# A change to a kernel

A Trainium2 kernel in Tile for eight cores. Each change is traced through the code before it is run; then its result is given, and at the end why.

## The inputs

From the reference program:

~~~python
D_MODEL = 2048
BATCH = 1
SEQ = 256
DEPTH = 1
HEAD_DIM = 128
ATTN_WIDTH = D_MODEL // 2
N_ATTN_HEADS = ATTN_WIDTH // HEAD_DIM
CONV_WIDTH = D_MODEL - ATTN_WIDTH
CONV_K = 3
IN_WIDTH = 3 * ATTN_WIDTH + 3 * CONV_WIDTH
D_FF = ((8 * D_MODEL // 3 + 255) // 256) * 256
N_MOD = 9
Q_BLOCK = 128
FFN_RES = 0.5
EPS = 1e-6
kernel_name = "hymba_stickbreak_shortconv_macaron_adaln"
_drawn_inputs = setup_float32
def setup_float32(seed: int = 0) -> dict:
    key = jax.random.key(0)
    ks = jax.random.split(key, 13)
    f32 = jnp.float32
    def nrm(k, shape, scale):
        return jax.random.normal(k, shape, f32) * scale
    return {
        "x": nrm(ks[0], (BATCH, SEQ, D_MODEL), 1.0),
        "c": nrm(ks[1], (BATCH, D_MODEL), 1.0),
        "w_ada": nrm(ks[2], (DEPTH, D_MODEL, N_MOD * D_MODEL), 0.5 * D_MODEL ** -0.5),
        "b_ada": nrm(ks[3], (DEPTH, N_MOD * D_MODEL), 0.02),
        "w1_gu": nrm(ks[4], (DEPTH, D_MODEL, 2 * D_FF), D_MODEL ** -0.5),
        "w1_down": nrm(ks[5], (DEPTH, D_FF, D_MODEL), D_FF ** -0.5),
        "w_in": nrm(ks[6], (DEPTH, D_MODEL, IN_WIDTH), D_MODEL ** -0.5),
        "q_norm_w": 1.0 + nrm(ks[7], (DEPTH, HEAD_DIM), 0.02),
        "k_norm_w": 1.0 + nrm(ks[8], (DEPTH, HEAD_DIM), 0.02),
        "conv_w": nrm(ks[9], (DEPTH, CONV_K, CONV_WIDTH), CONV_K ** -0.5),
        "w_out": nrm(ks[10], (DEPTH, D_MODEL, D_MODEL), D_MODEL ** -0.5),
        "w2_gu": nrm(ks[11], (DEPTH, D_MODEL, 2 * D_FF), D_MODEL ** -0.5),
        "w2_down": nrm(ks[12], (DEPTH, D_FF, D_MODEL), D_FF ** -0.5),
    }
def setup_float32(seed=0):
    import zlib
    import numpy as np
    out = dict(_drawn_inputs(seed))
    spreads = {}
    factors = {'q_norm_w': 28.813, 'k_norm_w': 25.244}
    for name, (base, spread) in spreads.items():
        noise = np.random.default_rng([zlib.crc32(name.encode()), seed]).standard_normal(out[name].shape)
        drawn = base * np.exp(spread * noise) if base else spread * noise
        out[name] = __import__('jax').numpy.asarray(drawn.astype(out[name].dtype))
    for name, factor in factors.items():
        out[name] = (out[name] * factor).astype(out[name].dtype)
    return out
def setup_inputs():
    return {k: jnp.asarray(v).astype(jnp.bfloat16) for k, v in setup_float32(0).items()}
~~~

## The kernel

This version passes the check below.

~~~python
from concourse import mybir, bass
from concourse.libnrt import PhysicalAddress, get_dma_mask_from_physical, logical_to_physical_core_id
from concourse.kernels.custom_comms.operand import DstId, remote_transfer
BF = mybir.dt.bfloat16
F32 = mybir.dt.float32
ACT = mybir.ActivationFunctionType
ALU = mybir.AluOpType
ET = mybir.EngineType
EPS = 1e-6
D = 2048
FF = 704
QUEUE = 800000
def input_shard_spec():
    ax = ("core_a", "core_b", "hbm")
    return {"w1_down": (None, ax, None), "w2_down": (None, ax, None), "w_in": (None, None, "core_a")}
def kernel(tc, ins, outs):
    nc = tc.nc
    out = outs[0]
    pid = None
    issued = []
    def sync(a, b):
        tc.add_manual_dep(a.ins, b.ins.name, mybir.DependencyInfo(mybir.DependencyClass.Sync, mybir.DependencyReason.DATA), reason="order")
    def dma(out, in_, after=None):
        i = nc.sync.dma_start(out=out, in_=in_)
        if after is not None:
            sync(i, after)
        size = max(out.nbytes(), 1 << 12)
        ahead = 0
        for j, n in reversed(issued):
            ahead += n
            if ahead > QUEUE:
                sync(i, j)
                break
        issued.append((i, size))
        return i
    v, s, g, pe = nc.vector, nc.scalar, nc.gpsimd, nc.tensor
    with tc.sbuf_pool(name="sb", bufs=1) as sb, tc.psum_pool(name="pp", bufs=8) as pp:
        def ps(cols=512, dt=F32):
            return pp.tile([128, cols], dt, name="ps", tag="ps")
        def T(shape, dt, name, **kw):
            return sb.tile(shape, dt, name=name, **kw)
        r_ss = [T([128, 8, 2], F32, "r_ss0")]
        r_md = T([128, 8, 4], F32, "r_md")
        bufU = [T([128, 2048], BF, f"bufU{h}") for h in range(2)]
        bufP = [T([128, 2048], BF, f"bufP{h}") for h in range(2)]
        bufH = [T([128, 2080], BF, f"bufH{h}") for h in range(2)]
        view = lambda b, f: b[:, 0:8 * f].rearrange("p (r f) -> p r f", r=8)
        r_fin = [view(bufU[i], 256) for i in range(2)]
        r_a1 = [view(bufP[h], 256) for h in range(2)]
        r_a2 = r_a1
        r_mx = r_a1
        r_h2 = [view(bufH[h], 260 - 2 * h) for h in range(2)]
        r_h3 = [view(bufH[h], 258 + 2 * h) for h in range(2)]
        r_ss = [r[:] for r in r_ss]
        recvs = r_ss + [r_md[:]] + [b[:] for b in bufU + bufP + bufH]
        w_gu = T([128, 16, 2, FF], BF, "w_gu")
        w_mx = T([128, 16, 128], BF, "w_mx")
        w_dn = T([128, 6, D], BF, "w_dn")
        xf = T([128, 16, 768], BF, "xf", tag="w_in")[:].rearrange("p a b -> p (a b)")[:, 0:2 * D].rearrange("p (h n) -> p h n", h=2)
        w_out = T([128, 16, 256], BF, "w_out")
        ada = {}
        ORDER = [1, 0, 2, 4, 3, 5, 7, 6, 8]
        brow = T([128, 256], BF, "brow")
        xin = T([128, 2, 256], BF, "xin")
        cin = T([128, 16], BF, "cin")
        cw = T([128, 2, 3], BF, "cw")
        sel = T([128, 8], F32, "sel")
        isat = T([128, 1], F32, "isat")
        qkw = T([128, 2], BF, "qkw")
        def load_ada(k, parts=range(4), after=None):
            m = ORDER[k]
            if parts[0] == 0:
                ada[k] = T([128, 16, 256], BF, f"ada{k}", tag=f"ada{k % 3}")
            for a in parts:
                dma(out=ada[k][:, 4 * a:4 * a + 4, :], in_=ins["w_ada"][0].rearrange("(p k) n -> p k n", k=16)[:, 4 * a:4 * a + 4, bass.ds(pid * 256 + D * m, 256)], after=after if a == parts[0] else None)
        def load_gu(w, pairs=range(8), after=None, small=(), gate=(0, 1)):
            gv = w.rearrange("(k p) n -> p k n", p=128)
            todo = list(small)
            for q in pairs:
                for hf in range(2):
                    dma(out=w_gu[:, 2 * q:2 * q + 2, hf, :], in_=gv[:, 2 * q:2 * q + 2, bass.ds(pid * FF + 5632 * hf, FF)], after=after if (q, hf) == gate else None)
                    if todo:
                        todo.pop(0)()
        def load_x(q):
            dma(out=xf[:, :, 512 * q:512 * q + 512], in_=ins["x"][0].rearrange("(h p) n -> p h n", p=128)[:, :, 512 * q:512 * q + 512])
        def mix_gu():
            for q in range(2):
                for hf in range(2):
                    v.tensor_copy(w_mx[:, 8 * q:8 * q + 8, 64 * hf:64 * hf + 64], w_gu[:, 8 * q:8 * q + 8, hf, 640:704])
        def load_dn(w, c0=0):
            for c in range(c0, 5):
                for e in range(2):
                    dma(out=w_dn[:, c, 1024 * e:1024 * e + 1024], in_=w[128 * c:128 * c + 128, 1024 * e:1024 * e + 1024])
            dma(out=w_dn[64:128, 5, :], in_=w[640:704, :])
        def load_cw(a):
            dma(out=cw[:, a, :], in_=ins["conv_w"][0].rearrange("k n -> n k")[bass.ds((pid & 3) * 256 + 128 * a, 128), :])
        small = [
            lambda: load_x(1),
            lambda: None,
            lambda: None,
            lambda: load_x(2),
            lambda: load_cw(0),
            lambda: load_x(3),
            lambda: load_cw(1),
            lambda: dma(out=qkw[:, 0:1], in_=ins["q_norm_w"].rearrange("o n -> n o")),
            lambda: dma(out=qkw[:, 1:2], in_=ins["k_norm_w"].rearrange("o n -> n o")),
            lambda: dma(out=isat[:], in_=sel[:, bass.ds(pid, 1)]),
        ]
        v.memset(brow[:], 0.0)
        v.memset(sel[:, 0:4], 1.0)
        v.memset(sel[:, 4:8], 0.0)
        v.memset(w_dn[0:64, 5, :], 0.0)
        s.dma_start(out=xf[:, :, 0:512], in_=ins["x"][0].rearrange("(h p) n -> p h n", p=128)[:, :, 0:512])
        s.dma_start(out=cin[:], in_=ins["c"][0].rearrange("(p k) -> p k", k=16))
        pid = nc.sync.partition_id()
        dma(out=xin[:], in_=ins["x"][0].rearrange("(h p) n -> p h n", p=128)[:, :, bass.ds(pid * 256, 256)])
        load_ada(0)
        dma(out=brow[0:9, :], in_=ins["b_ada"][0].rearrange("(m n) -> m n", m=9)[:, bass.ds(pid * 256, 256)])
        load_ada(1)
        def load_in(w_in, parts, after=None):
            inv = ins["w_in"][0].rearrange("(k p) n -> p k n", p=128)
            for j in parts:
                ty, a = j // 4, j % 4
                dma(out=w_in[:, 4 * a:4 * a + 4, 256 * ty:256 * ty + 256], in_=inv[:, 4 * a:4 * a + 4, bass.ds((pid & 3) * 256 + 1024 * ty, 256)], after=after if j == parts[0] else None)
        def load_out():
            for a in range(4):
                dma(out=w_out[:, 4 * a:4 * a + 4, :], in_=ins["w_out"][0].rearrange("(k p) n -> p k n", p=128)[:, 4 * a:4 * a + 4, bass.ds(pid * 256, 256)])
        ident = T([128, 128], BF, "ident")
        identF = T([128, 128], F32, "identF")
        oneD = T([128, 128], BF, "oneD")
        onesF = T([128, 128], F32, "onesF")
        ones1 = T([128, 1], BF, "ones1")
        nhalf = T([128, 4], F32, "nhalf")
        maskM = T([128, 128], BF, "maskM")
        zer = T([128, 257], F32, "zer")
        s.preload_act_table(ACT.Silu)
        g.memset(identF[:], 0.0)
        g.affine_select(out=identF[:], in_=identF[:], compare_op=ALU.not_equal, fill=1.0, base=0, pattern=[[-1, 128]], channel_multiplier=1)
        g.memset(maskM[:], 0.0)
        g.affine_select(out=maskM[:], in_=maskM[:], compare_op=ALU.is_gt, fill=-1e30, base=0, pattern=[[-1, 128]], channel_multiplier=1)
        v.tensor_copy(ident[:], identF[:])
        v.memset(onesF[:], 1.0)
        v.memset(ones1[:], 1.0)
        v.memset(oneD[:], 1.0 / 128)
        v.memset(nhalf[:], -0.5)
        v.memset(zer[:], 0.0)
        v.memset(zer[:, 0:1], 1.0)
        with tc.collective(replica_groups=[list(range(8))], shared_outs=recvs, sems=24) as cc:
            semi = [0]
            def bcast(dst, src, a2a=False):
                sem = cc.sems[semi[0]]
                semi[0] += 1
                kw = dict(rearrange="R p S f -> S p R f") if a2a else dict(repeat="R p f -> S p R f")
                n = cc.remote_dma_broadcast_einops(dst, src[:], remote_sem=sem, **kw)
                return lambda: cc.wait_inc(sem, n, acquire=[dst])
            def to0(dsts, srcs, last=False):
                *sems, done = cc.sems[semi[0]:semi[0] + len(srcs) + 1]
                semi[0] += len(srcs) + 1
                for arm in tc.SwitchCoreId([ET.Pool]):
                    rank = arm.logical % 8
                    p0 = logical_to_physical_core_id(arm.logical - rank, arm.node_id_4, trn_type="TRN2")
                    free = get_dma_mask_from_physical(int(arm) % 128, p0)
                    mask = sum(1 << e for e in [e for e in range(16) if free >> e & 1][:8])
                    pa = PhysicalAddress.from_phys(p0)
                    for dst, src, sem in zip(dsts, srcs, sems):
                        cc.remote_dma_fused([remote_transfer(dst_ids=[DstId(rid=pa.rid, pnc=pa.pnc)], dma_engine_mask=mask, remote_sem=sem.sem, src=src, dst=dst[:, rank, :])], local_sem=done)
                    if rank == 0:
                        for dst, sem in zip(dsts, sems):
                            cc.wait_inc(sem, 64, acquire=[dst])
                    cc.wait_inc(done, 8 * len(srcs), acquire_for_writing=srcs, block_collective=last)
            with tc.manual_schedule(engines={ET.PE, ET.SP, ET.Activation, ET.DVE, ET.Pool}):
                body(nc, tc, ins, out, locals())
def body(nc, tc, ins, out, L):
    v, s, g, pe = nc.vector, nc.scalar, nc.gpsimd, nc.tensor
    T, ps, bcast, to0 = L["T"], L["ps"], L["bcast"], L["to0"]
    ident, identF, oneD, onesF, ones1, nhalf, maskM, zer = (L[k] for k in ("ident", "identF", "oneD", "onesF", "ones1", "nhalf", "maskM", "zer"))
    w_gu, w_mx, w_dn, xf, w_out, ada, ORDER, brow = (L[k] for k in ("w_gu", "w_mx", "w_dn", "xf", "w_out", "ada", "ORDER", "brow"))
    xin, cin, cw, qkw, isat = (L[k] for k in ("xin", "cin", "cw", "qkw", "isat"))
    r_ss, r_md, r_a1, r_h2, r_mx, r_h3, r_a2, r_fin = (L[k] for k in ("r_ss", "r_md", "r_a1", "r_h2", "r_mx", "r_h3", "r_a2", "r_fin"))
    mm = pe.matmul
    load_ada, load_in, load_out, load_gu, load_dn, small, bufU, sync = (L[k] for k in ("load_ada", "load_in", "load_out", "load_gu", "load_dn", "small", "bufU", "sync"))
    mix_gu = L["mix_gu"]
    cact = T([128, 16], BF, "cact")
    s.activation(cact[:], cin[:], ACT.Silu)
    def warm(n):
        p = ps()
        for _ in range(n):
            mm(p[:], lhsT=oneD[:], rhs=oneD[:].unsqueeze(1).to_broadcast([128, 4, 128]), start=True, stop=True)
    mod = {}
    mp = {}
    def mods(k, t=None, kks=range(16), w=1):
        m = ORDER[k]
        if kks[0] == 0:
            mp[k] = ps(2 * w)
        p = mp[k]
        for kk in kks:
            for i in range(2):
                last = mm(p[:, w * i:w * i + w], lhsT=ada[k][:, kk, 128 * i:128 * i + 128], rhs=cact[:, kk:kk + 1].to_broadcast([128, w]), start=(kk == 0 and i == 0), stop=False, skip_group_check=True)
        if kks[-1] < 15:
            return last
        for i in range(2):
            last = mm(p[:, w * i:w * i + w], lhsT=brow[:, 128 * i:128 * i + 128], rhs=ident[:, m:m + 1].to_broadcast([128, w]), start=False, stop=True, skip_group_check=True)
        if t is None:
            t = mod[m] = T([128, 2], F32, f"mod{m}")[:]
        pv = p[:, 0::w]
        if m in (1, 4, 7):
            v.tensor_scalar(t, pv, 1.0, None, ALU.add)
        elif m in (2, 8):
            v.tensor_scalar(t, pv, 0.5, None, ALU.mult)
        else:
            v.tensor_copy(t, pv)
        return last
    X0 = T([128, 2, 256], F32, "X0", tag="Xa")
    X1 = T([128, 2, 256], F32, "X1")
    pt = ps(512, BF)
    for i in range(2):
        for h in range(2):
            pe.transpose(pt[:, 256 * i + 128 * h:256 * i + 128 * h + 128], xin[:, h, 128 * i:128 * i + 128], ident[:])
    v.tensor_copy(X0[:].rearrange("p i t -> p (i t)"), pt[:])
    def ssq_sq(k, X, halves):
        t0, t1 = 128 * halves[0], 128 * halves[-1] + 128
        sq = T([128, 2, t1 - t0], BF, f"sq{k}", tag="sq", bufs=1)
        s.activation(sq[:], X[:, :, t0:t1], ACT.Square, scale=D ** -0.5)
        return sq
    def ssq_mm(sq, dst, split=False):
        n = sq.shape[-1] // 128
        p = ps(2)
        for a in range(n):
            for i in range(2):
                mm(p[:, a:a + 1], lhsT=sq[:, i, 128 * a:128 * a + 128], rhs=ones1[:], start=(i == 0), stop=(i == 1))
        if split:
            v.tensor_scalar(dst[:, 0:1], p[:, 0:1], EPS / 8, None, ALU.add)
            return v.scalar_tensor_tensor(dst[:, 1:2], p[:, 0:1], EPS / 8, dst[:, 0:1], ALU.add, ALU.subtract)
        else:
            v.tensor_scalar(dst, p[:, 0:n], EPS / 8, None, ALU.add)
    nr = {}
    def red(k, src, split=True):
        n = 1 if split else src.shape[-1]
        ms = T([128, n], F32, f"ms{k}")
        if split:
            v.tensor_reduce(ms[:], src, mybir.AxisListType.XY, ALU.add)
        else:
            v.tensor_reduce(ms[:], src.rearrange("p r n -> p n r"), mybir.AxisListType.X, ALU.add)
        r = T([128, n], F32, f"r{k}")
        g.tensor_tensor(r[:], ms[:], nhalf[:, 0:n], ALU.pow)
        nr[k] = r
    def rdg(k):
        r = nr[k]
        dg = [T([128, 128], F32, f"dg{k}_{a}", tag=f"dg{a}") for a in range(r.shape[-1])]
        for a, t in enumerate(dg):
            v.tensor_scalar(t[:], identF[:], r[:, a:a + 1], None, ALU.mult)
        nr[k] = dg
    def rmm(k, copy=True):
        p = ps(256)
        for a, t in enumerate(nr[k]):
            mm(p[:, 128 * a:128 * a + 128], lhsT=onesF[:], rhs=t[:], start=True, stop=True)
        if not copy:
            return p
        rs = T([128, 128], F32, f"rs{k}", tag=f"rs{(k - 1) % 2}")
        s.activation(rs[:], p[:, 0:128], ACT.Copy)
        return rs
    def hred(k, src):
        if k == 2:
            h2w[1]()
        red(k, src[:, :, -2:])
    hs = {}
    def hs1(k, h, X, sc, n):
        hb = T([128, 2 * n + 2], BF, f"hb{k}", tag=f"hb{h}")
        hv = hb[:, 0:2 * n].rearrange("p (i t) -> p i t", i=2)
        x = X[:, :, 128 * h:128 * h + 128]
        sq = ssq_sq(k, X, [h])
        s.activation(hv[:, 0, 0:128], x[:, 0, :], ACT.Copy, scale=sc[:, 0:1])
        v.tensor_scalar(hv[:, 1, 0:128], x[:, 1, :], sc[:, 1:2], None, ALU.mult)
        hs[k] = hb, hv, sq, n
    def hs_sh(k, sh):
        v.tensor_copy(hs[k][1][:, :, 128:129], sh.rearrange("p (i o) -> p i o", o=1))
    def hs2(k, dst):
        hb, hv, sq, n = hs[k]
        return ssq_mm(sq, hb[:, 2 * n:2 * n + 2], True)
    def hs3(k, dst):
        return bcast(dst, hs[k][0])
    def hk(buf, n, kc):
        return buf[:, kc // 2, n * (kc % 2):n * (kc % 2) + n]
    ss0 = T([128, 2], F32, "ss0")
    ssq_mm(ssq_sq(0, X0, [0, 1]), ss0[:])
    w = bcast(r_ss[0], ss0)
    md = T([128, 4], F32, "md")
    mods(0, md[:, 0:2])
    w()
    red(0, r_ss[0], False)
    R = nr[0]
    def xn(q):
        for h in range(2):
            a = xf[:, h, 512 * q:512 * q + 512]
            if q and h:
                s.activation(a, a, ACT.Copy, scale=R[:, h:h + 1])
            else:
                v.tensor_scalar(a, a, R[:, h:h + 1], None, ALU.mult)
    px = [None] * 4
    def xt(q, chunks=range(4)):
        if chunks[0] == 0:
            px[q] = [ps(512, BF) for _ in range(2)]
        for a in chunks:
            for h in range(2):
                o = 256 * (a // 2) + 128 * h
                pe.transpose(px[q][a % 2][:, o:o + 128], xf[:, h, 512 * q + 128 * a:512 * q + 128 * a + 128], ident[:])
    def h1(kc):
        return bufU[kc // 8][:, 256 * (kc % 8):256 * (kc % 8) + 256]
    def xh(q):
        for a in range(4):
            kc = 4 * q + a
            sc, sh = r_md[:, kc // 2, kc % 2:kc % 2 + 1], r_md[:, kc // 2, 2 + kc % 2:3 + kc % 2]
            p = px[q][a % 2][:, 256 * (a // 2):256 * (a // 2) + 256]
            if a % 2:
                s.activation(h1(kc), p, ACT.Identity, scale=sc, bias=sh)
            else:
                v.tensor_scalar(h1(kc), p, sc, sh, ALU.mult, ALU.add)
    xn(0)
    warm(3)
    mods(1, md[:, 2:4], range(8), w=24)
    xt(0, (0, 1))
    mods(1, md[:, 2:4], range(8, 12), w=24)
    gate = mods(1, md[:, 2:4], (12,), w=24)
    mods(1, md[:, 2:4], range(13, 16), w=24)
    xt(0, (2, 3))
    w = bcast(r_md[:], md)
    load_gu(ins["w1_gu"][0], after=gate, small=small)
    load_dn(ins["w1_down"][0])
    load_ada(2)
    load_ada(3, (0, 1))
    warm(3)
    w()
    pg = [ps() for _ in range(5)]
    xh(0)
    for q in range(8):
        if q in (1, 3, 5):
            xn((q + 1) // 2)
            xt((q + 1) // 2)
            xh((q + 1) // 2)
        for hf in range(2):
            for kc in (2 * q, 2 * q + 1):
                for c in range(5):
                    mm(pg[c][:, 256 * hf:256 * hf + 256], lhsT=w_gu[:, kc, hf, 128 * c:128 * c + 128], rhs=h1(kc),
                       start=(kc == 0 and hf == 0), stop=(kc == 15), skip_group_check=True)
    w_in = T([128, 16, 768], BF, "w_in", tag="w_in")
    pg.append(ps())
    mix_gu()
    for kc in range(16):
        mm(pg[5][:, 0:256], lhsT=w_mx[:, kc, :], rhs=h1(kc), start=(kc == 0), stop=(kc == 15))
    act = T([128, 6, 256], BF, "act")
    v.memset(act[0:64, 5, :], 0.0)
    def glu(gp, up, dst, lo=0, src_lo=None):
        n = dst.shape[-1]
        sg = T([128, 256], F32, "sg", tag="sg", bufs=2)
        s.activation(sg[lo:128, 0:n], gp, ACT.Silu)
        v.tensor_tensor(dst, sg[lo:128, 0:n], up, ALU.mult)
    for c in range(5):
        glu(pg[c][:, 0:256], pg[c][:, 256:512], act[:, c, :])
    glu(pg[5][0:64, 0:256], pg[5][64:128, 0:256], act[64:128, 5, :], lo=64)
    dsrc = [T([128, 8, 256], BF, f"dsrc{h}") for h in range(2)]
    pq = {}
    def down_q(h, q, blocks=(0, 1, 2, 3)):
        if 0 in blocks:
            pq[h, q] = ps()
        p = pq[h, q]
        for b in blocks:
            kc = 4 * q + b
            for c in range(6):
                mm(p[:, 128 * b:128 * b + 128], lhsT=w_dn[:, c, 128 * kc:128 * kc + 128], rhs=act[:, c, 128 * h:128 * h + 128], start=(c == 0), stop=(c == 5))
        if 3 not in blocks:
            return
        o = dsrc[h][:, 2 * q:2 * q + 2, :].rearrange("p s f -> p (s f)")
        if q % 2:
            return s.activation(o, p[:], ACT.Copy)
        return v.tensor_copy(o, p[:])
    def sum8(recv, wait):
        wait()
        p = ps(recv.shape[-1])
        for r in range(8):
            mm(p[:], lhsT=ident[:], rhs=recv[:, r, :], start=(r == 0), stop=(r == 7))
        return p
    def resid(X, p, gain, Xp, h):
        for i in range(2):
            v.scalar_tensor_tensor(X[:, i, 128 * h:128 * h + 128], p[:, 128 * i:128 * i + 128], gain[:, i:i + 1], Xp[:, i, 128 * h:128 * h + 128], ALU.mult, ALU.add)
    s.preload_act_table(ACT.Sigmoid)
    h2w, ssw = [None, None], [None, None]
    def mid(h, w):
        p = sum8(r_a1[h], w)
        resid(X1, p, mod[2], X0, h)
    def mid1(p, h, i):
        v.scalar_tensor_tensor(X1[:, i, 128 * h:128 * h + 128], p[:, 128 * i:128 * i + 128], mod[2][:, i:i + 1], X0[:, i, 128 * h:128 * h + 128], ALU.mult, ALU.add)
    cvg = T([128, 1], F32, "cvg")
    g.tensor_scalar(cvg[:], isat[:], -1.0, 1.0, ALU.mult, ALU.add)
    cwf = T([128, 2, 3], F32, "cwf")
    g.tensor_scalar(cwf[:], cw[:], cvg[:], None, ALU.mult)
    qkf = T([128, 1], F32, "qkf")
    g.tensor_tensor(qkf[:], qkw[:, 0:1], qkw[:, 1:2], ALU.mult)
    g.tensor_scalar(qkf[:], qkf[:], 128 ** -0.5, -1.0, ALU.mult, ALU.add)
    g.tensor_scalar(qkf[:], qkf[:], isat[:], 1.0, ALU.mult, ALU.add)
    cu = T([128, 2, 258], BF, "cu")
    g.memset(cu[:, :, 0:2], 0.0)
    cdiag = T([128, 3, 2, 128], BF, "cdiag")
    for k in range(3):
        for a in range(2):
            v.tensor_scalar(cdiag[:, k, a, :], ident[:], cwf[:, a, k:k + 1], None, ALU.mult)
    kT = T([128, 2, 256], BF, "kT")
    vS = T([128, 2, 256], BF, "vS")
    p_ = T([128, 2, 258], F32, "p_")
    P = T([128, 2, 258], F32, "P")
    shw = T([128, 3, 2], F32, "shw")
    shq = T([128, 2], F32, "shq")
    st = [dict(), dict()]
    def proj(h, slot, blocks=(0, 1), kcs=range(16)):
        if h == 0 and slot == 0 and kcs[0] == 0:
            h2w[h]()
        n = 129 - h
        if 0 in blocks and kcs[0] == 0:
            st[h][slot] = ps()
        p = st[h][slot]
        for kc in kcs:
            for a in blocks:
                mm(p[:, n * a:n * a + n], lhsT=w_in[:, kc, 256 * slot + 128 * a:256 * slot + 128 * a + 128], rhs=hk(r_h2[h], n, kc),
                   start=(kc == 0 and a == 0), stop=(kc == 15), skip_group_check=True)
    def ev(h, slot, split=False):
        d = st[h]
        n = 129 - h
        pv = d[slot][:, 0:2 * n].rearrange("p (a t) -> p a t", a=2)
        if h == 0:
            v.tensor_copy(shw[:, slot, :].rearrange("p (a o) -> p a o", o=1), pv[:, :, 128:129])
            if slot == 0:
                v.tensor_scalar(shq[:], shw[:, 0, :], qkf[:], None, ALU.mult)
        t = T([128, 2, 128], F32, f"t{h}{slot}", tag=f"t{slot}")
        d["t"] = t
        v.tensor_tensor(t[:], pv[:, :, 0:128], d["R"][:].unsqueeze(1).to_broadcast([128, 2, 128]), ALU.mult)
        if slot == 0:
            qT = T([128, 2, 128], BF, f"qT{h}")
            sq = T([128, 2, 128], BF, f"sqq{h}", tag="sqq")
            for a in range(2):
                s.activation(sq[:, a, :], t[:, a, :], ACT.Square, bias=shw[:, 0, a:a + 1])
            for a in range(2):
                s.activation(qT[:, a, :], t[:, a, :], ACT.Identity, scale=qkf[:], bias=shq[:, a:a + 1])
            d.update(qT=qT, sqq=sq)
        elif slot == 1:
            sq = T([128, 2, 128], BF, f"sqk{h}", tag="sqk")
            for a in range(2):
                s.activation(sq[:, a, :], t[:, a, :], ACT.Square, bias=shw[:, 1, a:a + 1])
            d.update(sqk=sq)
            if not split:
                ev1b(h)
    def ev1a(h):
        ev(h, 1, True)
    def ev1b(h):
        d = st[h]
        kk = T([128, 2, 128], F32, f"kk{h}", tag="kk")
        for a in range(2):
            v.tensor_scalar(kk[:, a, :], d["t"][:, a, :], shw[:, 1, a:a + 1], None, ALU.add)
        d.update(kk=kk)
    def ev2a(h):
        ev(h, 2)
    def ev2b(h):
        d = st[h]
        vT = T([128, 2, 128], BF, f"vT{h}")
        for a in range(2):
            s.activation(vT[:, a, :], d["t"][:, a, :], ACT.Identity, bias=shw[:, 2, a:a + 1])
        d.update(vT=vT)
    def ev2c(h):
        d = st[h]
        for a in range(2):
            v.scalar_tensor_tensor(cu[:, a, 2 + 128 * h:130 + 128 * h], d["t"][:, a, :], shw[:, 2, a:a + 1], d["kk"][:, a, :], ALU.add, ALU.mult)
    def qn1(h):
        d = st[h]
        p = ps(4)
        for e, sq in enumerate((d["sqq"], d["sqk"])):
            for a in range(2):
                mm(p[:, 2 * e + a:2 * e + a + 1], lhsT=sq[:, a, :], rhs=oneD[:, 0:1], start=True, stop=True)
        d["np"] = p
    def qn1b(h):
        d = st[h]
        p = d["np"]
        ms = T([128, 4], F32, f"msk{h}")
        v.tensor_scalar(ms[:], p[:, 0:4], EPS, None, ALU.add)
        rq = T([128, 6], F32, f"rq{h}")
        g.tensor_tensor(rq[:, 2:4], ms[:, 2:4], nhalf[:, 2:4], ALU.pow)
        g.tensor_tensor(rq[:, 0:2], ms[:, 0:2], nhalf[:, 0:2], ALU.pow)
        g.tensor_scalar(rq[:, 4:6], rq[:, 0:2], -1.0, None, ALU.mult)
        d.update(rq=rq)
    def qdg(h):
        d = st[h]
        d["dg"] = [T([128, 128], F32, f"dgk{h}{a}", tag=f"dg{a}") for a in range(2)]
        for a in range(2):
            v.tensor_scalar(d["dg"][a][:], identF[:], d["rq"][:, 2 + a:3 + a], None, ALU.mult)
    def qmm(h):
        d = st[h]
        d["qp"] = p = ps(256)
        for a in range(2):
            mm(p[:, 128 * a:128 * a + 128], lhsT=onesF[:], rhs=d["dg"][a][:], start=True, stop=True)
    def kTm(h):
        d = st[h]
        v.tensor_tensor(kT[:, :, 128 * h:128 * h + 128], d["kk"][:], d["qp"][:].rearrange("p (a t) -> p a t", a=2), ALU.mult)
    def vtr(h):
        d = st[h]
        p = ps(256, BF)
        for a in range(2):
            pe.transpose(p[:, 128 * a:128 * a + 128], d["vT"][:, a, :], ident[:])
        d["vp"] = p
    def vtc(h):
        p = st[h]["vp"]
        s.activation(vS[:, :, 128 * h:128 * h + 128], p[:].rearrange("p (a t) -> p a t", a=2), ACT.Copy)
    def zz1(h):
        d = st[h]
        N = 128 * (h + 1)
        z = ps()
        d.update(z=z)
        d.update(sg=T([128, 2, 256], F32, f"sz{h}", tag="sz"), at=T([128, 2, 256], BF, f"at{h}", tag="at"))
        g.memset(p_[:, :, N:N + 1], 0.0)
        for a in range(2):
            mm(z[:, 256 * a + N - 128:256 * a + N], lhsT=ident[:], rhs=maskM[:], start=(a == 0), stop=False, skip_group_check=True)
            mm(z[:, 256 * a:256 * a + N], lhsT=d["qT"][:, a, :], rhs=kT[:, a, 0:N], start=False, stop=True, skip_group_check=True)
    def zz2(h, a, parts=range(2)):
        d = st[h]
        N = 128 * (h + 1)
        zv = d["z"][:, 256 * a:256 * a + N]
        if 0 in parts:
            s.activation(p_[:, a, 0:N], zv, ACT.Sigmoid, scale=d["rq"][:, 4 + a:5 + a])
        if 1 in parts:
            s.activation(d["sg"][:, a, 0:N], zv, ACT.Sigmoid, scale=d["rq"][:, a:a + 1])
    def zz3(h, a):
        N = 128 * (h + 1)
        v.tensor_tensor_scan(P[:, a, 1:N + 1][:, ::-1], p_[:, a, 1:N + 1][:, ::-1], zer[:, 0:N], 0.0, ALU.mult, ALU.add)
    def zz4(h, a):
        d = st[h]
        N = 128 * (h + 1)
        v.tensor_tensor(d["at"][:, a, 0:N], d["sg"][:, a, 0:N], P[:, a, 1:N + 1], ALU.mult)
    def zz(h):
        zz1(h)
        for a in range(2):
            zz2(h, a)
            zz3(h, a)
            zz4(h, a)
    def conv(h):
        d = st[h]
        p = ps(256)
        for a in range(2):
            for k in range(3):
                mm(p[:, 128 * a:128 * a + 128], lhsT=cdiag[:, k, a, :], rhs=cu[:, a, k + 128 * h:k + 128 + 128 * h], start=(k == 0), stop=(k == 2))
        d["cp"] = p
    def convy(h):
        d = st[h]
        y = T([128, 256], F32, f"y{h}", tag="y")
        v.tensor_tensor(y[:], d["cp"][:], d["qT"][:].rearrange("p a t -> p (a t)"), ALU.mult)
        d.update(y=y)
    def aT(h):
        d = st[h]
        pa = ps(512, BF)
        for a in range(2):
            for b in range(h + 1):
                pe.transpose(pa[:, 256 * a + 128 * b:256 * a + 128 * b + 128], d["at"][:, a, 128 * b:128 * b + 128], ident[:])
        d["pa"] = pa
    def aTc(h):
        d = st[h]
        pa = d["pa"]
        t_ = T([128, 2, 256], BF, f"aT{h}", tag="aT")
        N = 128 * (h + 1)
        d.update(aT=t_)
        return v.tensor_copy(t_[:, :, 0:N], pa[:].rearrange("p (a s) -> p a s", a=2)[:, :, 0:N])
    def av(h):
        d = st[h]
        po = ps(256)
        for a in range(2):
            for b in range(h + 1):
                mm(po[:, 128 * a:128 * a + 128], lhsT=vS[:, a, 128 * b:128 * b + 128], rhs=d["aT"][:, a, 128 * b:128 * b + 128], start=(b == 0), stop=(b == h))
        ob = T([128, 256], BF, f"ob{h}")
        last = v.scalar_tensor_tensor(ob[:], po[:], isat[:], d["y"][:], ALU.mult, ALU.add)
        d["w"] = bcast(r_mx[h], ob)
        return last
    h3w = [None, None]
    xt_ = {}
    def x2t(h):
        if h == 0:
            xt_["late"] = T([128, 6144], F32, "late", tag="w_in")
        p = ps(256)
        for i in range(2):
            mm(p[:, 128 * i:128 * i + 128], lhsT=X2[:, i, 128 * h:128 * h + 128], rhs=identF[:], start=True, stop=True)
        s.activation(xt_["late"][:, 4096 + 256 * h:4352 + 256 * h], p[:], ACT.Copy)
    X2 = T([128, 2, 256], F32, "X2", tag="Xa")
    po = {}
    def outp(h, kcs=range(16)):
        if kcs[0] == 0:
            st[h]["w"]()
            po[h] = ps(256)
        for kc in kcs:
            for i in range(2):
                mm(po[h][:, 128 * i:128 * i + 128], lhsT=w_out[:, kc, 128 * i:128 * i + 128], rhs=r_mx[h][:, kc // 2, 128 * (kc % 2):128 * (kc % 2) + 128],
                   start=(kc == 0 and i == 0), stop=(kc == 15), skip_group_check=True)
    def x2(h, i):
        v.scalar_tensor_tensor(X2[:, i, 128 * h:128 * h + 128], po[h][:, 128 * i:128 * i + 128], mod[5][:, i:i + 1], X1[:, i, 128 * h:128 * h + 128], ALU.mult, ALU.add)
    for q in range(4):
        pq[0, q] = ps()
    def dnA(c, kc):
        mm(pq[0, kc // 4][:, 128 * (kc % 4):128 * (kc % 4) + 128], lhsT=w_dn[:, c, 128 * kc:128 * kc + 128], rhs=act[:, c, 0:128],
           start=(c == 0 and kc % 4 == 0), stop=(c == 5), skip_group_check=True)
    for c in range(4):
        for kc in range(16):
            dnA(c, kc)
    for q in range(4):
        for c in (4, 5):
            for kc in range(4 * q, 4 * q + 4):
                dnA(c, kc)
        o = dsrc[0][:, 2 * q:2 * q + 2, :].rearrange("p s f -> p (s f)")
        if q % 2:
            last = s.activation(o, pq[0, q][:], ACT.Copy)
        else:
            v.tensor_copy(o, pq[0, q][:])
    wA = bcast(r_a1[0], dsrc[0], a2a=True)
    load_ada(3, (2, 3), after=last)
    load_ada(4)
    load_in(w_in, range(3))
    mods(2)
    down_q(1, 0)
    down_q(1, 1)
    mid(0, wA)
    mods(3)
    hs1(1, 0, X1, mod[4], 129)
    down_q(1, 2)
    down_q(1, 3, (0,))
    hs2(1, r_h2[0])
    mods(4)
    hs_sh(1, mod[3])
    h2w[0] = hs3(1, r_h2[0])
    last = down_q(1, 3, (1, 2, 3))
    wB = bcast(r_a1[1], dsrc[1], a2a=True)
    load_in(w_in, range(3, 8), after=last)
    warm(2)
    proj(0, 0, kcs=range(12))
    hred(1, r_h2[0])
    rdg(1)
    pB = sum8(r_a1[1], wB)
    mid1(pB, 1, 0)
    mid1(pB, 1, 1)
    st[0]["R"] = rmm(1)
    hs1(2, 1, X1, mod[4], 128)
    proj(0, 0, kcs=range(12, 16))
    last = hs2(2, r_h2[1])
    h2w[1] = hs3(2, r_h2[1])
    load_in(w_in, range(8, 12), after=last)
    load_out()
    load_ada(5)
    ev(0, 0)
    warm(2)
    proj(0, 1)
    hred(2, r_h2[1])
    ev1a(0)
    ev1b(0)
    rdg(2)
    proj(1, 0, (0,))
    qn1(0)
    qn1b(0)
    st[1]["R"] = rmm(2)
    proj(1, 0, (1,))
    ev(1, 0)
    proj(0, 2, (0,))
    qdg(0)
    qmm(0)
    kTm(0)
    proj(0, 2, (1,))
    zz1(0)
    ev2a(0)
    zz2(0, 0)
    zz2(0, 1)
    ev2c(0)
    zz3(0, 0)
    zz4(0, 0)
    zz3(0, 1)
    zz4(0, 1)
    ev2b(0)
    proj(1, 1, (0,))
    conv(0)
    convy(0)
    proj(1, 1, (1,))
    aT(0)
    vtr(0)
    last = aTc(0)
    vtc(0)
    ev1a(1)
    proj(1, 2, kcs=range(4))
    last = av(0)
    load_ada(6, (0, 1))
    load_ada(6, (2, 3), after=last)
    load_gu(ins["w2_gu"][0], range(2))
    ev1b(1)
    proj(1, 2, kcs=range(4, 10))
    qn1(1)
    qn1b(1)
    proj(1, 2, kcs=range(10, 16))
    qdg(1)
    mods(5)
    qmm(1)
    kTm(1)
    ev2a(1)
    ev2c(1)
    outp(0, range(4))
    zz1(1)
    for e in range(2):
        for a in range(2):
            zz2(1, a, (e,))
    zz3(1, 0)
    zz3(1, 1)
    ev2b(1)
    outp(0, range(4, 16))
    x2(0, 0)
    x2(0, 1)
    zz4(1, 0)
    mods(6)
    hs1(3, 0, X2, mod[7], 128)
    zz4(1, 1)
    conv(1)
    hs2(3, r_h3[0])
    h3w[0] = hs3(3, r_h3[0])
    convy(1)
    vtr(1)
    vtc(1)
    aT(1)
    aTc(1)
    warm(2)
    last = av(1)
    load_ada(7, after=last)
    load_gu(ins["w2_gu"][0], range(2, 3))
    warm(2)
    x2t(0)
    warm(1)
    act2 = act
    shg = T([128, 11], F32, "shg")
    bufP1 = L["bufP"][1]
    late = xt_["late"]
    X2t = late[:, 4096:4608].rearrange("p (h f) -> p h f", h=2)
    G3 = late[:, 3072:3328]
    gs = T([128, 2, 256], BF, "gs")
    ones = T([128, 128], BF, "ones")
    v.memset(ones[:], 1.0)
    cactF = T([128, 16], F32, "cactF")
    v.tensor_copy(cactF[:], cact[:])
    pgs = [None, None]
    rs3 = [None, None]
    def blk(h, j):
        n, per = 128 + h, 4 - h
        return pgs[h][j // per], n * (j % per)
    def up2(h, kc):
        n = 128 + h
        if kc == 0:
            h3w[h]()
            pgs[h] = [ps() for _ in range(3 + h)]
        for j in range(10):
            p, o = blk(h, j)
            mm(p[:, o:o + n], lhsT=w_gu[:, kc, j % 2, 128 * (j // 2):128 * (j // 2) + 128], rhs=hk(r_h3[h], n, kc),
               start=(kc == 0 and o == 0), stop=(kc == 15), skip_group_check=True)
    def up2_mix(h):
        n = 128 + h
        p, o = blk(h, 10)
        for kc in range(16):
            mm(p[:, o:o + n], lhsT=w_mx[:, kc, :], rhs=hk(r_h3[h], n, kc), start=(kc == 0 and o == 0), stop=(kc == 15), skip_group_check=True)
    def shift2(qs):
        for q in qs:
            m = min(3, 11 - 3 * q)
            pv = pgs[1][q][:, 0:129 * m].rearrange("p (j t) -> p j t", t=129)
            v.tensor_copy(shg[:, 3 * q:3 * q + m].rearrange("p (j o) -> p j o", o=1), pv[:, :, 128:129])
    def glu2a(h, q):
        n, per = 128 + h, 4 - h
        tt = late[:, 1536 * h:1536 * h + 1408].rearrange("p (j t) -> p j t", t=128)
        m = min(per, 11 - per * q)
        pv = pgs[h][q][:, 0:n * m].rearrange("p (j t) -> p j t", t=n)
        v.tensor_tensor(tt[:, per * q:per * q + m, :], pv[:, :, 0:128], rs3[h][:].unsqueeze(1).to_broadcast([128, m, 128]), ALU.mult)
    def glu2b(h, c):
        tt = late[:, 1536 * h:1536 * h + 1408].rearrange("p (j t) -> p j t", t=128)
        jg, ju = (2 * c, 2 * c + 1) if c < 5 else (10, 10)
        lo = 0 if c < 5 else 64
        hi = 128 if c < 5 else 64
        sg = T([128, 256], F32, "sg", tag="sg", bufs=2)
        s.activation(sg[lo:128, 0:128], tt[0:hi, jg, :], ACT.Silu, bias=shg[0:hi, jg:jg + 1])
        v.scalar_tensor_tensor(act2[lo:128, c, 128 * h:128 * h + 128], tt[lo:128, ju, :], shg[lo:128, ju:ju + 1], sg[lo:128, 0:128], ALU.add, ALU.mult)
    order = [(0, 0), (0, 1), (0, 2), (1, 0), (1, 1)]
    for q in range(3, 8):
        order += [(0, q), (1, q - 1)]
    order.append((1, 7))
    for h, k in [(h, 2 * q + e) for h, q in order for e in range(2)]:
        up2(h, k)
        if h:
            if k == 0:
                hred(4, r_h3[1])
                rdg(4)
            if k == 2:
                rs3[1] = rmm(4)
            continue
        if k == 0:
            s.preload_act_table(ACT.Silu)
            hred(3, r_h3[0])
            rdg(3)
        if k == 1:
            rs3[0] = rmm(3)
            outp(1)
            x2(1, 0)
            x2(1, 1)
            hs1(4, 1, X2, mod[7], 129)
        if k == 2:
            mods(7)
            hs_sh(4, mod[6])
            last = hs2(4, r_h3[1])
            h3w[1] = hs3(4, r_h3[1])
            x2t(1)
            load_gu(ins["w2_gu"][0], range(3, 8), after=last, gate=(3, 0))
            load_ada(8)
            load_dn(ins["w2_down"][0])
        if k == 15:
            mix_gu()
            acc = [late[:, 4608 + 256 * j:4864 + 256 * j] for j in range(6)]
            v.tensor_scalar(acc[0], brow[:], identF[:, 8:9], None, ALU.mult)
            v.tensor_scalar(acc[1], ada[8][:, 0, :], cactF[:, 0:1], None, ALU.mult)
            for kk in range(1, 10):
                a = acc[(kk + 1) % 2]
                v.scalar_tensor_tensor(a, ada[8][:, kk, :], cactF[:, kk:kk + 1], a, ALU.mult, ALU.add)
            v.tensor_tensor(acc[0], acc[0], acc[1], ALU.add)
            for kk, j in zip(range(10, 16), (2, 3, 4, 5, 3, 4)):
                s.activation(acc[j], ada[8][:, kk, :], ACT.Copy, scale=cactF[:, kk:kk + 1])
                if j > 2:
                    g.tensor_tensor(acc[2], acc[2], acc[j], ALU.add)
            g.tensor_tensor(acc[2], acc[2], acc[0], ALU.add)
            g.tensor_copy(gs[:, 0, :], acc[2])
            g.tensor_tensor(gs[:, 1, :], acc[2], gs[:, 0, :], ALU.subtract)
        if k == 15:
            up2_mix(0)
            for q in range(3):
                glu2a(0, q)
    up2_mix(1)
    shift2(range(3))
    for c in range(4):
        glu2b(0, c)
    shift2([3])
    for c in range(4, 6):
        glu2b(0, c)
    for q in range(4):
        glu2a(1, q)
    for c in range(6):
        glu2b(1, c)
    dw = []
    pd = [ps() for _ in range(4)]
    for c in range(6):
        for n in range(4):
            mm(pd[n][:], lhsT=act2[:, c, 0:128], rhs=w_dn[:, c, 512 * n:512 * n + 512], start=(c == 0), stop=(c == 5))
    for n in range(4):
        o = dsrc[0][:, 2 * n:2 * n + 2, :].rearrange("p s f -> p (s f)")
        if n % 2:
            s.activation(o, pd[n][:], ACT.Copy)
        else:
            v.tensor_copy(o, pd[n][:])
    dw.append(bcast(r_a2[0], dsrc[0], a2a=True))
    fo = [T([128, 256], BF, f"fo{h}") for h in range(2)]
    fw = []
    def fin(h, p, c0):
        n = p.shape[-1]
        t = late[:, 3328 + 256 * h + c0:3328 + 256 * h + c0 + n]
        v.tensor_tensor(t, p, G3[:, c0:c0 + n], ALU.mult)
        v.tensor_tensor(fo[h][:, c0:c0 + n], t, X2t[:, h, c0:c0 + n], ALU.add)
    wj = [w_dn[:, c, :].rearrange("p (s j f) -> p j s f", s=8, j=4) for c in range(6)]
    PIECES = [(0, 128), (128, 192), (192, 256)]
    cut = lambda b, k: b[:, 8 * PIECES[k][0]:8 * PIECES[k][1]].rearrange("p (s f) -> p s f", s=8)
    bv = [cut(dsrc[1][:].rearrange("p s f -> p (s f)"), k) for k in range(3)]
    rv = [cut(bufP1, k) for k in range(3)]
    wb = []
    for j in range(4):
        parts = [(0, 64)] if j < 3 else [(0, 32), (32, 64)]
        k = max(j - 1, 0)
        for f0, f1 in parts:
            p = ps(8 * (f1 - f0))
            for c in range(6):
                mm(p[:], lhsT=act2[:, c, 128:256], rhs=wj[c][:, j, :, f0:f1], start=(c == 0), stop=(c == 5))
            o = bv[k][:, :, 64 * (j == 1) + f0:64 * (j == 1) + f1]
            pv = p[:].rearrange("p (s f) -> p s f", s=8)
            if j == 3 and f0 == 0:
                v.tensor_copy(o, pv)
            else:
                s.activation(o, pv, ACT.Copy)
        if j == 0:
            pG = ps(256)
            for i in range(2):
                mm(pG[:], lhsT=ones[:], rhs=gs[:, i, :], start=(i == 0), stop=(i == 1))
            s.activation(G3, pG[:], ACT.Copy, scale=0.5)
            dw[0]()
            sA = late[:, 3840:4096]
            v.tensor_reduce(sA, r_a2[0].rearrange("p r f -> p f r"), mybir.AxisListType.X, ALU.add)
            fin(0, sA, 0)
        if j == 3:
            to0([r_fin[0]], [fo[0][:]])
        if j >= 1:
            wb.append(bcast(rv[k], bv[k], a2a=True))
    for k in range(3):
        fin(1, sum8(rv[k], wb[k])[:], PIECES[k][0])
    to0([r_fin[1][:, :, :128], r_fin[1][:, :, 128:]], [fo[1][:, :128], fo[1][:, 128:]], last=True)
    with tc.If(L["pid"] == 0):
        for h in range(2):
            nc.sync.dma_start(out=out[0, 128 * h:128 * h + 128, :], in_=r_fin[h].rearrange("p r f -> p (r f)"))
~~~

## The check

Each version is built for the chip and then run in the instruction-level simulator with its race detector on. The run must end, and the outputs must be finite and agree with the reference within bounds. A version can fail by a data race, a semaphore race, a deadlock, NaN or inf, wrong values, a read of memory that it has not written, or a refusal by the build. The simulator fills memory that was never written with NaN and refuses most reads of bytes that still belong to an earlier tile. Tile gives a tile its slot at its first write; tiles of one tag take their slots in the order in which the code first writes them, while other ready work may be reordered; a deadlock over slots is found when the kernel is built.

## Change 1, to the kernel above

~~~diff
--- before.py
+++ after.py
@@ -87,11 +87,15 @@
             for q in range(2):
                 for hf in range(2):
                     v.tensor_copy(w_mx[:, 8 * q:8 * q + 8, 64 * hf:64 * hf + 64], w_gu[:, 8 * q:8 * q + 8, hf, 640:704])
-        def load_dn(w, c0=0):
-            for c in range(c0, 5):
+        def load_dn(w, halves=False):
+            for c in range(5):
                 for e in range(2):
                     dma(out=w_dn[:, c, 1024 * e:1024 * e + 1024], in_=w[128 * c:128 * c + 128, 1024 * e:1024 * e + 1024])
-            dma(out=w_dn[64:128, 5, :], in_=w[640:704, :])
+            if not halves:
+                dma(out=w_dn[64:128, 5, :], in_=w[640:704, :])
+                return
+            for e in range(2):
+                dma(out=w_dn[64 * e:64 * e + 64, 5, 1024 * e:1024 * e + 1024], in_=w[640:704, 1024 * e:1024 * e + 1024])
         def load_cw(a):
             dma(out=cw[:, a, :], in_=ins["conv_w"][0].rearrange("k n -> n k")[bass.ds((pid & 3) * 256 + 128 * a, 128), :])
         small = [
@@ -629,6 +633,7 @@
     h2w[0] = hs3(1, r_h2[0])
     last = down_q(1, 3, (1, 2, 3))
     wB = bcast(r_a1[1], dsrc[1], a2a=True)
+    g.memset(w_dn[64:128, 5, 0:1024], 0.0)
     load_in(w_in, range(3, 8), after=last)
     warm(2)
     proj(0, 0, kcs=range(12))
@@ -777,6 +782,8 @@
         sg = T([128, 256], F32, "sg", tag="sg", bufs=2)
         s.activation(sg[lo:128, 0:128], tt[0:hi, jg, :], ACT.Silu, bias=shg[0:hi, jg:jg + 1])
         v.scalar_tensor_tensor(act2[lo:128, c, 128 * h:128 * h + 128], tt[lo:128, ju, :], shg[lo:128, ju:ju + 1], sg[lo:128, 0:128], ALU.add, ALU.mult)
+        if lo:
+            s.activation(act2[0:64, c, 128 * h:128 * h + 128], act2[64:128, c, 128 * h:128 * h + 128], ACT.Copy)
     order = [(0, 0), (0, 1), (0, 2), (1, 0), (1, 1)]
     for q in range(3, 8):
         order += [(0, q), (1, q - 1)]
@@ -808,7 +815,7 @@
             x2t(1)
             load_gu(ins["w2_gu"][0], range(3, 8), after=last, gate=(3, 0))
             load_ada(8)
-            load_dn(ins["w2_down"][0])
+            load_dn(ins["w2_down"][0], True)
         if k == 15:
             mix_gu()
             acc = [late[:, 4608 + 256 * j:4864 + 256 * j] for j in range(6)]
@@ -842,9 +849,19 @@
         glu2b(1, c)
     dw = []
     pd = [ps() for _ in range(4)]
-    for c in range(6):
+    for c in range(5):
         for n in range(4):
-            mm(pd[n][:], lhsT=act2[:, c, 0:128], rhs=w_dn[:, c, 512 * n:512 * n + 512], start=(c == 0), stop=(c == 5))
+            mm(pd[n][:], lhsT=act2[:, c, 0:128], rhs=w_dn[:, c, 512 * n:512 * n + 512], start=(c == 0), stop=False, skip_group_check=True)
+    wj = [w_dn[:, c, :].rearrange("p (s j f) -> p j s f", s=8, j=4) for c in range(6)]
+    pj = [ps() for _ in range(3)]
+    lo64, hi64 = slice(0, 64), slice(64, 128)
+    for n in range(2):
+        for e, r in enumerate((lo64, hi64)):
+            mm(pd[n + 2 * e][:], lhsT=act2[r, 5, 0:128], rhs=w_dn[r, 5, 512 * (n + 2 * e):512 * (n + 2 * e) + 512], start=False, stop=True, skip_group_check=True)
+    for j in range(3):
+        for e, r in enumerate((lo64, hi64)):
+            b = (j + e) % 3
+            mm(pj[b][:, 256 * e:256 * e + 256], lhsT=act2[r, 5, 128:256], rhs=wj[5][r, b, 4 * e:4 * e + 4, :], start=(b == j + e and not (e == 0 and j > 0)), stop=False, skip_group_check=True)
     for n in range(4):
         o = dsrc[0][:, 2 * n:2 * n + 2, :].rearrange("p s f -> p (s f)")
         if n % 2:
@@ -859,7 +876,6 @@
         t = late[:, 3328 + 256 * h + c0:3328 + 256 * h + c0 + n]
         v.tensor_tensor(t, p, G3[:, c0:c0 + n], ALU.mult)
         v.tensor_tensor(fo[h][:, c0:c0 + n], t, X2t[:, h, c0:c0 + n], ALU.add)
-    wj = [w_dn[:, c, :].rearrange("p (s j f) -> p j s f", s=8, j=4) for c in range(6)]
     PIECES = [(0, 128), (128, 192), (192, 256)]
     cut = lambda b, k: b[:, 8 * PIECES[k][0]:8 * PIECES[k][1]].rearrange("p (s f) -> p s f", s=8)
     bv = [cut(dsrc[1][:].rearrange("p s f -> p (s f)"), k) for k in range(3)]
@@ -869,9 +885,9 @@
         parts = [(0, 64)] if j < 3 else [(0, 32), (32, 64)]
         k = max(j - 1, 0)
         for f0, f1 in parts:
-            p = ps(8 * (f1 - f0))
-            for c in range(6):
-                mm(p[:], lhsT=act2[:, c, 128:256], rhs=wj[c][:, j, :, f0:f1], start=(c == 0), stop=(c == 5))
+            p = pj[j] if j < 3 else ps(8 * (f1 - f0))
+            for c in range(6 if j == 3 else 5):
+                mm(p[:], lhsT=act2[:, c, 128:256], rhs=wj[c][:, j, :, f0:f1], start=(c == 0 and j == 3), stop=(c == (5 if j == 3 else 4)), skip_group_check=True)
             o = bv[k][:, :, 64 * (j == 1) + f0:64 * (j == 1) + f1]
             pv = p[:].rearrange("p (s f) -> p s f", s=8)
             if j == 3 and f0 == 0:
~~~

### Trace

1. The hunks in order.
 - `load_dn` gains `halves`. With it, chunk 5 is loaded as rows 0:64, columns 0:1024 and rows 64:128, columns 1024:2048 of `w_dn`.
 - A Pool memset writes `w_dn[64:128, 5, 0:1024]` after `wB`.
 - `glu2b` gains an ACT copy from `act2[64:128, 5]` to `act2[0:64, 5]`.
 - The second down load passes `True`.
 - The h=0 down loop stops at c=4. K=64 matmuls finish `pd` and open three new banks `pj`, and `wj` moves up.
 - The late `wj` line goes.
 - The j loop adds c=0..4 onto `pj[j]` for j<3 and keeps all six chunks for j=3.

2. `load_dn`, bytes of chunk 5. The w1 call has `halves=False`, so it still writes rows 64:128 of all columns. Rows 0:64 keep `v.memset(w_dn[0:64, 5, :], 0.0)`. In the w2 call, e=0 writes rows 0:64, columns 0:1023, and e=1 writes rows 64:128, columns 1024:2047, each from `w[640:704]`. Rows 0:64, columns 1024:2047 stay zero from the first memset. Rows 64:128, columns 0:1023 would hold stale w1 data, except for the added memset. All four quarters are therefore defined.

3. Is the memset ordered? It follows `down_q(1, 3, (1, 2, 3))`, the last first-FFN reader of chunk 5. Tile tracks the write after those PE reads. The preceding `bcast(r_a1[1], dsrc[1], ...)` needs evacuations of the same matmuls, so Pool gains no wait that PE could be waiting for in turn. The target is SBUF, which Pool may write. The later DMAs cover other quarters. The j=3 reader follows in program order and gets its dependency.

4. `act2` halves. For c=5, `lo=64`, so DVE writes `act2[64:128, 5, ...]` and ACT then copies it to partitions 0:64. The shift is through dim 0 of each operand, like `sg[lo:128]` from `tt[0:hi]` just above it. `act` had zero in rows 0:64 from its memset, and first-FFN reads of it are long past. The source write and this read are on different engines, so Tile places a semaphore. Copy is in every activation table set, so Silu stays loaded.

5. j=3 with all 128 rows: for s<4 the product is rows 0:64 data plus rows 64:128 times zero. For s>=4 it is the reverse. Each weight is counted once, so the value is right.

6. `pd`. Full matmuls c=0..4 start at c=0. Then n=0 gives rows 0:64 to `pd[0]` with columns 0:512 and rows 64:128 to `pd[2]` with columns 1024:1536. n=1 gives `pd[1]` and `pd[3]`. Each K=64 matmul reads the half that holds data, adds onto set bits and stops. Among these four, no bank is written by both 64-row tiles.

7. `pj` flags by hand.
 - j=0: e=0 writes `pj[0][0:256]`, start true. e=1 writes `pj[1][256:512]`, b=1, start true.
 - j=1: e=0 writes `pj[1][0:256]`, start false because `e == 0 and j > 0`. e=1 writes `pj[2][256:512]`, start true.
 - j=2: e=0 writes `pj[2][0:256]`, start false. e=1 has b=0 against j+e=3, so `pj[0][256:512]`, start false.
 
 Each bank has one start, on its first matmul. The other half finds clear bits and overwrites, one of the two idioms the Trainium skill's PSUM page allows for disjoint columns. The later c=0..4 with start false adds. The rhs `wj[5][r, b, 4e:4e+4, :]` is 4*64=256 columns, and with 256*s it lands in the correct column half. Values are sound if the writes land.

8. Do two row tiles meet in a bank? The issue order is pj0 (rows 0:64), pj1 (rows 64:128), pj1 (rows 0:64), pj2 (rows 64:128), pj2 (rows 0:64), pj0 (rows 64:128). The second and third are neighbours, write the same bank and all four quadrants (M=128), and come from different row tiles. The fourth and fifth do the same in pj2. The rotation separates the two members of one j, but places e=1 of j beside e=0 of j+1.

9. Does anything hold the third until the second is done? It shares rows 0:64 with the first, so it can follow the first. By the skill's tensor engine page, matmuls in distinct row groups start about 4 ns apart, so the second ends after the first by about that much, and the third can begin while the second is still writing. In-order completion does not forbid overlap. There is no semaphore: both are on PE, and Tile gives two TensorE instructions queue order only, which is stated not to suffice across row tiles. The columns are disjoint, but the PSUM page states that two TensorE writes from different row tiles of one tiling mode into one bank and quadrant raise a collision. No printed line closes this.

10. Later `pj` matmuls use all 128 rows and so share rows with every earlier tile. The earlier full matmuls on `pd` do likewise. The exposed pairs are those of step 8.

11. Bank slots. `pd` holds 4 and `pj` 3, so 7 of 8, and `pG` takes the eighth. Earlier `pgs` banks are freed by `glu2a`, which waits on nothing later from PE. The two j=3 tiles come after `pd` is evacuated and `pj[0]` is read by ACT. First writes run pd, pj0, pj1, pj2, pG, as coded, and no cycle appears.

12. Names: `wj` is defined before its first use, `pj` is written before the loop, and `lo64` and `hi64` are slices. Starts at partitions 0 and 64 are legal row-tile positions.

13. Weighing: data placement, accumulate flags, slots and Pool order close. The one open place is the shared bank across row tiles in pj1 and pj2, with nothing ordering the pairs. The forecast is a PSUM bank conflict reported as a race. The doubt is whether the check treats PE queue order as ordering there; if it does, the values come out right and the version passes.

Verdict before the run: it fails with a data race (chance of passing: 42 in 100).

### Result

The version failed with a data race.

~~~text
concourse.bass_interp.WorkerRaceCondition: Worker process crashed during simulation: 1 (exit code 1), 2 (exit code 1), 3 (exit code 1), 4 (exit code 1), 5 (exit code 1), 6 (exit code 1), 7 (exit code 1), 8 (exit code 1)
Worker 1 raised bass_rust.PsumBankConflict: PSUM bank conflict (core 0): PE WRITE(ps_2171) and the earlier PE WRITE(ps_2171) both use PSUM bank 0, partitions 0-31, and nothing orders them: the earlier instruction is PE instruction #2806 and engine PE is only synchronized with PE instructions through #2754. PSUM collision: two Tensor Engine matmuls from different row tiles (stationary operands at SBUF partitions 64 and 0, tiling mode 64x128) write the same PSUM bank quadrant (partitions 0-127 and 0-127) without ordering. The PE array runs different row tiles of one tiling mode concurrently; on  [cut]
Prior Instruction I-2178 :  PE Matmult out=[dt.float32@ps_2171_set+256:[[512, 128], [1, 256]]] in=[dt.bfloat16@w_dn_110_set+797760:[[12288, 64], [256, 4], [1, 64]], dt.bfloat16@act_571_set+99712:[[1536, 64], [1, 128]]] start_tensor_calc=True stop_tensor_calc=False tile_size=(64, 128) tile_position=(64, 0) ldweights=False  layer=timed_kernel
Current Instruction I-2179 :  PE Matmult out=[dt.float32@ps_2171_set:[[512, 128], [1, 256]]] in=[dt.bfloat16@w_dn_110_set+10304:[[12288, 64], [256, 4], [1, 64]], dt.bfloat16@act_571_set+1408:[[1536, 64], [1, 128]]] start_tensor_calc=False stop_tensor_calc=False tile_size=(64, 128) tile_position=(0, 0) ldweights=False  layer=timed_kernel
Prior Instruction Traceback:
File "kernel.py", line 176, in kernel
body(nc, tc, ins, out, locals())
File "kernel.py", line 864, in body
mm(pj[b][:, 256 * e:256 * e + 256], lhsT=act2[r, 5, 128:256], rhs=wj[5][r, b, 4 * e:4 * e + 4, :], start=(b == j + e and not (e == 0 and j > 0)), stop=False, skip_group_check=True)
Current Instru
~~~

## Trying a fix

Steps 8 and 9 found it: I-2178 is j=0, e=1 (rows 64:128, columns 256:512) and I-2179 is j=1, e=0 (rows 0:64), neighbours in `pj[1]`, here `ps_2171`. `pj[2]` and `pj[0]` mix tiles too. Each bank needs one row tile; four banks suffice.

~~~diff
--- before.py
+++ after.py
@@ -854,5 +854,5 @@
             mm(pd[n][:], lhsT=act2[:, c, 0:128], rhs=w_dn[:, c, 512 * n:512 * n + 512], start=(c == 0), stop=False, skip_group_check=True)
     wj = [w_dn[:, c, :].rearrange("p (s j f) -> p j s f", s=8, j=4) for c in range(6)]
-    pj = [ps() for _ in range(3)]
+    pj = [ps() for _ in range(4)]
     lo64, hi64 = slice(0, 64), slice(64, 128)
     for n in range(2):
@@ -861,6 +861,5 @@
     for j in range(3):
         for e, r in enumerate((lo64, hi64)):
-            b = (j + e) % 3
-            mm(pj[b][:, 256 * e:256 * e + 256], lhsT=act2[r, 5, 128:256], rhs=wj[5][r, b, 4 * e:4 * e + 4, :], start=(b == j + e and not (e == 0 and j > 0)), stop=False, skip_group_check=True)
+            mm(pj[2 * (j // 2) + e][:, 256 * (j % 2):256 * (j % 2) + 256], lhsT=act2[r, 5, 128:256], rhs=wj[5][r, j, 4 * e:4 * e + 4, :], start=(j != 1), stop=False, skip_group_check=True)
     for n in range(4):
         o = dsrc[0][:, 2 * n:2 * n + 2, :].rearrange("p s f -> p (s f)")
@@ -886,13 +885,18 @@
         k = max(j - 1, 0)
         for f0, f1 in parts:
-            p = pj[j] if j < 3 else ps(8 * (f1 - f0))
+            if j < 3:
+                dst = [(pj[2 * (j // 2) + e][:, 256 * (j % 2):256 * (j % 2) + 256], slice(4 * e, 4 * e + 4)) for e in range(2)]
+            else:
+                dst = [(ps(8 * (f1 - f0))[:], slice(0, 8))]
             for c in range(6 if j == 3 else 5):
-                mm(p[:], lhsT=act2[:, c, 128:256], rhs=wj[c][:, j, :, f0:f1], start=(c == 0 and j == 3), stop=(c == (5 if j == 3 else 4)), skip_group_check=True)
-            o = bv[k][:, :, 64 * (j == 1) + f0:64 * (j == 1) + f1]
-            pv = p[:].rearrange("p (s f) -> p s f", s=8)
-            if j == 3 and f0 == 0:
-                v.tensor_copy(o, pv)
-            else:
-                s.activation(o, pv, ACT.Copy)
+                for p, r in dst:
+                    mm(p, lhsT=act2[:, c, 128:256], rhs=wj[c][:, j, r, f0:f1], start=(c == 0 and j == 3), stop=(c == (5 if j == 3 else 4)), skip_group_check=True)
+            for p, r in dst:
+                o = bv[k][:, r, 64 * (j == 1) + f0:64 * (j == 1) + f1]
+                pv = p.rearrange("p (s f) -> p s f", f=f1 - f0)
+                if j == 3 and f0 == 0:
+                    v.tensor_copy(o, pv)
+                else:
+                    s.activation(o, pv, ACT.Copy)
         if j == 0:
             pG = ps(256)
~~~

`pj[0]` and `pj[2]` now take only rows 0:64, `pj[1]` and `pj[3]` only rows 64:128, until the full-row matmuls. Each bank starts once; the j=1 half overwrites clear bits. PSUM is exactly full, 4 + 4 banks, so `pG` waits for the evacuation of `pd[0]`, which needs nothing later from PE. Reading the j=0 half beside j=1 writes rests on Tile's bank ordering. A later hidden fault is the main doubt. Chance of passing: 82 in 100.

The patched version passed the check.

The run confirms that giving each `pj` bank one row tile closes the conflict; the patched version was not run on a chip. The patch cures the fault and keeps every K=64 pair. It gives up the 512-column matmuls of c=0..4 for j<3, now two of 256, and a bank per j: j=1 shares banks that ACT reads for j=0. Issuing each pair in its own trip of the later loop, into two fresh tiles, would be another place.

## Why change 1 failed

The Trainium skill's PSUM page decides it: two TensorE writes from different row tiles of one tiling mode into one bank and quadrant need ordering, even on disjoint columns. The message shows that PE queue order is none: both writes are on PE, and it still reports that nothing orders them. Before the change each down matmul used all 128 rows, so a bank never met two row tiles.

A chip would be harmed: that page reports error 1004 for such writes at four or more fp32 columns, and these have 256.

The trace in hindsight. Steps 8 and 9 decided it, and the run bore them out.

The flags of step 7 recount correctly: starts fall on pj0 e=0, pj1 e=1 and pj2 e=1.

Step 10, "The exposed pairs are those of step 8", omits pj0: rows 0:64 write it first and rows 64:128 sixth, with no semaphore either. Whether the checker would report that pair, or the pj2 pair, was not run; the patched version removes all three.

The doubt in step 13 is settled: the checker does not accept PE queue order across row tiles of one tiling mode in one bank and quadrant. The trace named no second fault, and the patched version showed none.

To carry over. When a change splits a contraction into row tiles, list for each PSUM bank and quadrant which row tiles of one tiling mode write it; if two do with nothing ordering them, disjoint columns and issue order do not save it.
